# A change to a kernel

A Trainium2 kernel in raw Bass. Each change is traced through the code before it is run; then its result is given, and at the end why.

## The inputs

From the reference program:

~~~python
D_MODEL = 1024
BATCH = 1
SEQ = 512
DEPTH = 1
POOL_WINDOWS = (2, 4, 8, 16)
N_POOL_GROUPS = len(POOL_WINDOWS)
POOL_GROUP = D_MODEL // 8
POOL_WIDTH = POOL_GROUP * N_POOL_GROUPS
HEAD_DIM = 64
N_HEADS = D_MODEL // HEAD_DIM
N_KV_GROUPS = 2
HEADS_PER_GROUP = N_HEADS // N_KV_GROUPS
ATTN_WIDTH = N_HEADS * HEAD_DIM
N_NSA_BRANCHES = 3
KV_WIDTH = N_NSA_BRANCHES * 2 * N_KV_GROUPS * HEAD_DIM
CMP_BLOCK = 32
CMP_STRIDE = 16
CMP_HIDDEN = 128
SLC_BLOCK = 64
SLC_TOP_N = 8
WINDOW = 512
Q_BLOCK = 32
ROPE_THETA = 10000.0
SCALE = HEAD_DIM ** -0.5
FORCE_BONUS = 1000.0
NEG_INF = -1e30
N_MERGE = 2
OFF_Q = POOL_WIDTH
OFF_KV = OFF_Q + ATTN_WIDTH
OFF_NSA_G = OFF_KV + KV_WIDTH
OFF_MERGE_G = OFF_NSA_G + N_NSA_BRANCHES * N_HEADS
IN_WIDTH = OFF_MERGE_G + N_MERGE * D_MODEL
D_FF = 2752
CONV_WIDTH = 3
EPS = 1e-6
DEPTH_2 = 2
DA_HEADS = 8
DA_HEAD_DIM = 64
DA_WIDTH = DA_HEADS * 2 * DA_HEAD_DIM
SSD_WIDTH = D_MODEL
SSD_HEAD_DIM = 64
SSD_GROUPS = 2
SSD_STATE = 128
def setup_inputs(seed=0):
    out = dict(first_inputs(seed))
    for name, value in second_inputs(seed + 1).items():
        if name != "x":
            out[name + "_2"] = value
    return out
def setup_inputs(seed=0):
    import zlib
    import numpy as np
    out = dict(_drawn_inputs(seed))
    spreads = {}
    factors = {'q_norm_w': 8.0,
     'k_norm_w': 8.0,
     'cmp_b1': 8.0,
     'conv_b': 3.392,
     'norm_a_2': 3.36,
     'conv_b_a_2': 4.269,
     'ssd_norm_a_2': 5.769,
     'lambda_q1_a_2': 5.325,
     'lambda_k1_a_2': 8.0,
     'subln_a_2': 8.0,
     'norm_c_2': 8.0,
     'b_in_c_2': 6.68,
     'sinks_c_2': 21.776,
     'final_norm_2': 7.983,
     'd_skip_a_2': 8.0}
    for name, (base, spread) in spreads.items():
        noise = np.random.default_rng([zlib.crc32(name.encode()), seed]).standard_normal(out[name].shape)
        drawn = base * np.exp(spread * noise) if base else spread * noise
        out[name] = __import__('jax').numpy.asarray(drawn.astype(out[name].dtype))
    for name, factor in factors.items():
        out[name] = (out[name] * factor).astype(out[name].dtype)
    return out
~~~

## The kernel

This version passes the check below. Parts that the changes do not touch are left out, as marked.

~~~python
from contextlib import ExitStack
import numpy as np
import concourse.bass as bass
from concourse import mybir
F32 = mybir.dt.float32
F32R = mybir.dt.float32r
ACT = mybir.ActivationFunctionType
ALU = mybir.AluOpType
AX = mybir.AxisListType.X
P = 128
S = 512
D = 1024
# ... lines 13 to 15 left out
NEG = -1e30
# ... lines 17 to 33 left out
SSD_H = 16
CH = S // P
# ... lines 36 to 50 left out
def pack_params(a):
# ... lines 52 to 67 left out
        return np.concatenate([v, v], axis=0)
# ... lines 69 to 78 left out
        "convb_g": tiles(cb[:DFF]), "convb_v": value_tiles(cb[DFF:]),
        "norm_a": tiles(a["norm_a_2"]),
        "conv_a": np.concatenate([tiles(a["conv_w_a_2"][0, t]) for t in range(4)], axis=1),
        "convb_a": tiles(a["conv_b_a_2"]),
        "dt_bias": rows(a["dt_bias_a_2"].T), "a_log": rows(a["a_log_a_2"].T),
        "d_skip": tiles(np.repeat(a["d_skip_a_2"][0], HD)),
        "ssd_norm": tiles(a["ssd_norm_a_2"]),
        "lam": rows(np.stack([a["lambda_q1_a_2"][0], a["lambda_k1_a_2"][0],
                              a["lambda_q2_a_2"][0], a["lambda_k2_a_2"][0]], axis=1)),
        "subln": tiles(a["subln_a_2"]), "norm_c": tiles(a["norm_c_2"]),
        "b_q": tiles(b_in[:1024]), "b_k": tiles(b_in[1024:1152]), "b_v": tiles(b_in[1152:1280]), "b_g": tiles(b_in[OFF_G_C:]),
        "sinks": np.tile(a["sinks_c_2"][0][None, :], (P, 1)),
        "final": tiles(a["final_norm_2"]),
    }
# ... lines 93 to 99 stand in the diff
    CCOL[_n] = _o
    _o += _c
NCON = _o
def make_consts():
    f = np.float32
    i = np.arange(P)
    freqs = (f(10000.0) ** (-np.arange(32, dtype=f) / f(32))).astype(f)
    ang = (np.arange(S, dtype=f)[:, None] * freqs[None, :]).astype(f)
    cos = np.cos(ang.astype(np.float64)).T
    sin = np.sin(ang.astype(np.float64)).T
    perm = np.zeros((P, P), f)
    for j in range(P):
        perm[j ^ 32, j] = 1.0
    t = np.arange(S).reshape(TT, P).T
# ... lines 114 to 118 left out
    sel = np.zeros((P, SSD_H, P), f)
    selp = np.zeros((P, 8, P), f)
    for h in range(SSD_H):
        sel[h, h, :] = 1.0
        selp[h, h // 2, 64 * (h % 2):64 * (h % 2) + 64] = 1.0
    c = np.arange(512)
    rel = (c[None, :] - 384) - i[:, None]
    c2 = np.arange(256)
    rel2 = (c2[None, :] - 128) - i[:, None]
    got = {
        "ident": np.eye(P), "ones": np.ones((P, P)), "eps1": np.full((P, 1), EPS1), "eps2": np.full((P, 1), EPS2),
        "halves": (i[:, None] // 64 == np.arange(2)[None, :]).astype(f),
        "maskc": np.where(ok, 0.0, NEG).reshape(P, -1), "keepc": ok.reshape(P, -1).astype(f),
        "cos": np.concatenate([cos] * 4), "sin": np.concatenate([-sin, sin] * 2),
# ... lines 133 to 139 stand in the diff
    return np.ascontiguousarray(np.concatenate([got[n] for n, _ in CONSTS], axis=1), dtype=f)
WEIGHTS = ["w_in", "pool_w", "cmp_w1", "cmp_w2", "w_pool_br", "w_attn_br", "w_o", "w_up", "w_down",
           "w_in_a_2", "w_out_a_2", "w_in_c_2", "w_out_c_2"]
AHEAD = 2
TOTAL_ITEMS = 112
def two_blocks(nc, x, par, con, fin, w, out):
    ctx = ExitStack()
    K = 1024
    base = nc.sbuf_base
    base += -base % 64
    room = nc.sbuf_usable_end - base
    def at(name, offset, shape, dt=F32):
        size = 4 * int(np.prod(shape))
        assert offset + size <= room, (name, offset + size, room)
        return nc.alloc_sbuf_tensor_at(name, [P] + list(shape), dt, offset=base + offset)
    def sem(name):
        return ctx.enter_context(nc.semaphore(name))
    W_RAW, W_HI, W_LO, X_AT, H_HI, H_LO, Y, PAR_AT, CON_AT = (0, 16 * K, 32 * K, 48 * K, 64 * K, 80 * K, 96 * K,
# ... lines 158 to 169 left out
    identr = at("identr", CON_AT + 1024, [128], F32R)
# ... lines 171 to 174 left out
    def pcol_at(name, t, rows=P):
        return parm[0:rows, bass.ds(PCOL[name] + t, 1)]
    bank = [ctx.enter_context(nc.psum_tensor(f"bank{i}", [P, S], F32)) for i in range(8)]
# ... lines 178 to 259 left out
    got_con, got_wrow = sem("got_con"), sem("got_wrow")
# ... lines 261 to 296 left out
    class HalfNorm:
# ... lines 298 to 409 left out
        def spread(self, pe, h):
            pe.wait_ge(n_inv, self.c["inv"] + 2 * h + 2)
            out = bank[(self.a, self.b)[h] + 1]
            for t in range(2 * h, 2 * h + 2):
                mm = pe.transpose(out[:, P * t:P * t + P], rrn[:, t:t + 1].to_broadcast([P, P]), ident[:, :])
# ... lines 415 to 444 left out
    SM = Y + 84 * K + 512
# ... lines 446 to 453 left out
    kcb = at("kcb", SM + 960, [2, 64])
    nm = at("nm", SM + 1472, [2, TT])
    sm = at("sm", SM + 1504, [2, TT])
    rs = at("rs", SM + 896, [2, TT])
    gel = at("gel", SM + 1600, [2, 2, NCMP])
    w2d = at("w2d", SM + 2112, [128])
    w2v = at("w2v", SM + 2624, [64])
    caus = at("caus", SM + 1536, [S])
    oh = at("oh", Y + 32 * K, [KT, S], F32R)
    ol = at("ol", Y, [KT, S], F32R)
    pct = at("pct", SC_AT, [4, S])
    pr = at("pr", SC_AT + 8 * K, [2, 1280])
    vc = at("vc", SC_AT + 18 * K, [2, 4, HD])
    sc_all = at("sc_all", Y, [4 * S])
    sc = [at(f"sc{j}", Y + 2 * K * (3, 0, 1, 2)[j], [TT, 4, 32]) for j in range(4)]
    got_x = [sem(f"got_x{t}") for t in range(TT)]
    got_rope, got_cmp, w_first = sem("got_rope"), sem("got_cmp"), sem("w_first")
    got_caus = sem("got_caus")
    x_root, x_norm, x_turned, x_high, x_low = sem("x_root"), sem("x_norm"), sem("x_turned"), sem("x_high"), sem("x_low")
    xt_turned, xt_done = sem("xt_turned"), sem("xt_done")
    r_z, r_mm, r_inv, r_wide, r_norm, r_done = (sem("r_z"), sem("r_mm"), sem("r_inv"), sem("r_wide"),
                                                sem("r_norm"), sem("r_done"))
    vcz_ready, v_high, v_low, g_gate = sem("vcz_ready"), sem("v_high"), sem("v_low"), sem("g_gate")
    kd_high, kd_low, q_hi, q_lo = sem("kd_high"), sem("kd_low"), sem("q_hi"), sem("q_lo")
    c_win, c_mm, c_gelu, c_out, c_pad = sem("c_win"), sem("c_mm"), sem("c_gelu"), sem("c_out"), sem("c_pad")
    c_cell, c_soft, c_p, c_turn = sem("c_cell"), sem("c_soft"), sem("c_p"), sem("c_turn")
    ROPE = 16 * 9
    r_swap = [sem("r_swap0"), sem("r_swap1")]
    def roped(n):
        return kr[:, n, :] if n < 3 else qt[:, n - 3, :]
    def rope_in(act, n, src, weight):
        p = n % 2
        if n >= 2:
            act.wait_ge(r_done, n - 1)
        act.activation(kw[:, p, :], src, ACT.Copy, scale=weight)
# ... lines 489 to 509 left out
    def wide(act, n):
# ... lines 511 to 513 left out
        act.activation(rwide[:, n % 2, :, :].rearrange("p t (h d) -> p t h d", h=2),
                       rq[:, 8 * n:8 * n + 8].rearrange("p (t h) -> p t h", h=2).unsqueeze(3)
                       .to_broadcast([P, TT, 2, HD]), ACT.Copy).then_inc(r_wide, 1)
# ... lines 517 to 553 left out
    def cmp_in(dve, j, src):
        dve.wait_ge(c_cell, 2 * j + 1)
        dve.wait_ge(c_pad, 3)
        for i in range(TT):
            ins = dve.tensor_tensor(sc[j][:, i, :, 0:NCMP],
                                    src[:, P * i:P * i + P].rearrange("p (h n) -> p h n", n=32)[:, :, 0:NCMP],
                                    mc[:, i:i + 1, :].to_broadcast([P, 4, NCMP]), ALU.add)
        dch(dve, ins)
        dve.sem_inc(c_cell, 1)
    def cmp_sub(dve, j):
        dch(dve, dve.tensor_reduce(cmx[:, :], cmp_cells(j), AX, ALU.max))
        dve.tensor_tensor(cmp_cells(j), cmp_cells(j), cmx[:, :].unsqueeze(2).to_broadcast([P, 16, NCMP]),
# ... lines 566 to 577 left out
    def cmp_prob(dve, j):
        flat_crs = crs[:, :, :].rearrange("p t h -> p (t h)")
        dch(dve, dve.tensor_tensor(cmp_cells(j), cmp_cells(j), flat_crs.unsqueeze(2).to_broadcast([P, 16, NCMP]),
                                   ALU.mult))
        head = sc[j][:, 0, :, 0:NCMP]
        dve.tensor_tensor(head, head, keep[:, 0:1, :].to_broadcast([P, 4, NCMP]), ALU.mult).then_inc(c_p, 1)
# ... lines 584 to 586 left out
    def block1_front():
# ... lines 588 to 592 left out
        def _(sp):
# ... lines 594 to 604 left out
            for dst, name in ((cosr, "cos"), (sinr, "sin"), (halves, "halves"), (ones, "ones")):
                n = dst.shape[1]
                sp.dma_start(dst[:, :], con[:, CCOL[name]:CCOL[name] + n]).then_inc(got_rope, 16)
            for dst, name in ((mc, "maskc"), (keep, "keepc")):
                sp.dma_start(dst[:, :, :], con[:, CCOL[name]:CCOL[name] + TT * NCMP].rearrange(
# ... lines 610 to 625 left out
        def _(pe):
# ... lines 627 to 635 left out
            pe.wait_ge(got_con, CON_K)
# ... lines 637 to 678 left out
            for n in range(KT):
# ... lines 680 to 697 left out
                if n == 1:
# ... lines 699 to 701 left out
                    for a in range(2):
# ... lines 703 to 705 left out
                        mm.then_inc(c_mm, 1)
                if n == 2:
# ... lines 708 to 713 left out
                    mm.then_inc(c_mm, 1)
# ... lines 715 to 723 left out
        def _(act):
            act.dma_start(ident[:, :], con[:, CCOL["ident"]:CCOL["ident"] + 128]).then_inc(got_con, 16)
            act.dma_start(parm[:, :], par).then_inc(got_con, 16)
# ... lines 727 to 734 left out
            act.wait_ge(got_con, CON_K)
            act.activation(identr[:, :], ident[:, :], ACT.Copy)
# ... lines 737 to 796 left out
            for n in range(KT):
                if n == 2:
                    act.wait_ge(c_mm, 2)
# ... lines 800 to 815 left out
        def _(dve):
# ... lines 817 to 877 left out
            for n in range(1, KT):
                if n == 3:
                    dve.wait_ge(c_mm, 3)
# ... lines 881 to 900 left out
        def _(pool):
# ... lines 902 to 910 left out
            pool.wait_ge(c_mm, 2)
            pool.memset(sc_all[:, :], 0.0).then_inc(c_pad, 1)
            for n in range(5, 11):
                rope_swap(pool, n)
                if n == 8:
                    pool.wait_ge(c_mm, 3)
                    pool.memset(caus[:, 0:S - P], 0.0).then_inc(c_pad, 1)
    def windows(eng, a, own=None):
        src = kr[:, 0, :] if a == 0 else vcz[:, :]
        m = src.rearrange("p (m b) -> p b m", b=CMP_STRIDE)
        for half in range(2):
            for odd in range(2):
                for g in range(2):
                    rows, to = slice(HD * g, HD * g + HD), slice(HD * odd, HD * odd + HD)
                    c0 = PCOL["pos"] + 32 * a + 16 * half + odd
                    ins = eng.tensor_tensor(win[to, a, 8 * half:8 * half + 8, NCMP * g:NCMP * g + NCMP],
                                            m[rows, odd::2, half:half + NCMP],
                                            parm[rows, c0:c0 + 15:2].unsqueeze(2).to_broadcast([HD, 8, NCMP]),
# ... lines 929 to 943 left out
    FAR = 3e38
    def masked_least(dve, scores, bias, factor, least, start=FAR):
# ... lines 946 to 956 left out
    p_pad, p_mean, p_landed, g_landed = sem("p_pad"), sem("p_mean"), sem("p_landed"), sem("g_landed")
    gch = Chain("pool_own")
    PIECES = 4 * (PV_T + GATE_T)
    def block1_attention():
# ... lines 961 to 965 left out
            return sum(SHARE[v % len(SHARE)] for v in range(min(u + 1, UNITS)))
        assert done_pieces(UNITS) == PIECES
        def done_tiles(u):
            return done_pieces(u) // 4
        def drained_in(t):
            return min(u for u in range(UNITS + 2) if done_tiles(u - 1) > t)
        def queries_low(eng, p, own):
            eng.wait_ge(q_hi, p + 1)
            for e in range(2):
                rows, other = slice(HD * e, HD * e + HD), slice(HD - HD * e, P - HD * e)
                own(eng, eng.tensor_tensor(qs[other, p % 2, e, :], qt[rows, p, :],
                                           qs[rows, p % 2, e, :].bitcast(F32), ALU.subtract))
            eng.sem_inc(q_lo, 1)
        @block.sync
        def _(sp):
            for j in range(2):
                load_item(sp, n0 + j, 0, full_item(n0 + j, w["w_in"], 0, IC * j))
            sp.wait_ge(c_mm, 3)
            sp.dma_start(caus[:, S - P:S], con[:, CCOL["causal"]:CCOL["causal"] + P]).then_inc(got_caus, 16)
            with sp.Fori(0, KT // 2) as i:
                for j in range(2):
                    load_item(sp, n0 + 2 + j, i, full_item(n0 + 2 + j, w["w_in"], 0, OFF_MG + IC * j + 2 * IC * i))
        @block.gpsimd
        def _(pool):
            pool.wait_ge(c_turn, 2)
            pool.dma_start(rc[:, :, :], con[:, CCOL["rcnt"]:CCOL["rcnt"] + 64].rearrange(
                "p (g n) -> p g n", g=4)).then_inc(p_landed, 16)
            pool.memset(pa[:, :, 0:16], 0.0)
            pool.memset(pu[:, 0:16], 0.0).then_inc(p_pad, 1)
            pool.wait_ge(p_landed, 16)
            pool.wait_ge(p_pad, 1)
            def queries_due(t):
                for p in range(1, NH // 2):
                    if (drained_in(t - 1) if t else -1) <= 4 * p - 3 < drained_in(t):
                        queries_low(pool, p, gch)
            for g, wd in enumerate(POOL_WINDOWS):
                queries_due(g)
                pool.wait_ge(drained, m0 + g + 1)
                if g:
                    pool.wait_ge(spilled, 16 * g)
                src, step, flip = pu, 1, 0
                while step < wd:
                    to = pa[:, flip, :]
                    gch(pool, pool.tensor_tensor(to[:, 16:16 + S], src[:, 16:16 + S], src[:, 16 - step:16 + S - step],
                                                 ALU.add))
                    src, step, flip = to, 2 * step, 1 - flip
                pool.tensor_tensor(stage[:, 0:16], src[:, 16:32], rc[:, g, :], ALU.mult)
# ... lines 1013 to 1185 left out
        def _(dve):
            def maxima(u, rows):
                if u >= 2 and rows[0] == 0:
                    dve.wait_ge(p_exp, 4 * (u - 1))
                for i in rows:
                    dve.wait_ge(s_done, 4 * u + i + 1)
                    masked_least(dve, score_rows(i), caus[:, S - P * (i + 1):S], 1.0,
# ... lines 1193 to 1203 left out
            def low(u, n):
                dve.wait_ge(t_high, 3 * u + n + 1)
                for src, to in turned(n):
                    ins = dve.tensor_tensor(ptl[to], src, pth[to].bitcast(F32), ALU.subtract)
                ins.then_inc(t_low, 1)
            def out_sum(h):
                rows = slice(HD * (h % 2), HD * (h % 2) + HD)
                dve.wait_ge(o_half, h + 1)
                dve.tensor_tensor(osum[rows, :], bank[6][0:HD, :], osum[rows, :], ALU.add).then_inc(o_out, 1)
            def out_low(p):
                if p == 3:
                    dve.wait_ge(p_mean, PV_T)
                if p == NH // 2 - 1:
                    dve.wait_ge(spilled, 16 * (PV_T + GATE_T))
                dve.wait_ge(o_high, p + 1)
                dve.tensor_tensor(ol[:, p, :], osum[:, :], oh[:, p, :].bitcast(F32), ALU.subtract).then_inc(o_low, 1)
            queries_low(dve, 0, dch)
            dve.wait_ge(got_caus, 16)
            dve.wait_ge(c_pad, 4)
            cmp_in(dve, 2, bank[7])
            scale_r(dve, 9)
            rope_out(dve, 10)
            maxima(0, range(TT))
            scale_r(dve, 10)
            cmp_in(dve, 3, bank[5])
            scaled(0)
            split_lo(dve, n0 + 1)
            for u in range(UNITS + 2):
                if 1 <= u <= UNITS:
                    low(u - 1, 0)
                    low(u - 1, 1)
                if u + 1 < UNITS:
                    maxima(u + 1, range(2))
                if u % 2 and u >= 3:
                    out_sum((u - 3) // 2)
# ... lines 1239 to 1274 left out
    def block1_merge():
# ... lines 1276 to 1287 left out
        def _(pool):
# ... lines 1289 to 1295 left out
            pool.dma_start(pm[:, :, :], aside[0:PV_T].rearrange("t p n -> p t n")).then_inc(p_landed, 16)
            pool.dma_start(pw[:, :, :], w["pool_w"].rearrange("g c d -> c g d")).then_inc(p_landed, 16)
            pool.wait_ge(pv_done, UNITS)
            gates(0)
            for i in range(1, MI):
                pool.wait_ge(g_full, AHEAD + 4 * i)
                gates(i)
        @block.tensor
        def _(pe):
            for i in range(MI):
                c = 4 * (i % 2)
                a, b = n0 + 2 * i, n0 + 2 * i + 1
                if i == 0:
                    pe.wait_ge(p_exp, 4 * UNITS)
                elif i > 1:
                    pe.wait_ge(g_pool, AHEAD + 2 * (i - 1))
                item_ready(pe, a)
                if i == 0:
                    for k in range(KT):
                        pe.wait_ge(o_low, k + 1)
                        if k == 5:
                            pe.wait_ge(p_landed, 48)
                            pe.wait_ge(t_low, 3 * UNITS)
                            for g in range(4):
                                if g == 2:
                                    pe.wait_ge(o_out, NH)
                                    pe.wait_ge(drained, m0)
                                pe.matmul(bank[4 + g][:, :], pw[:, g, :], pm[:, g, :], start=True, stop=True) \
                                    .then_inc(p_mm, 1)
                        for t in range(2):
                            mm = passes(pe, bank[c + t][:, :], (whi[:, a % 2, k, P * t:P * t + P],
                                                                wlo[:, a % 2, k, P * t:P * t + P]),
                                        (oh[:, k, :], ol[:, k, :]), k == 0, k == KT - 1)
                            if k == KT - 1:
                                mm.then_inc(tiles, 1)
                else:
                    for t in range(2):
                        tile_of(pe, a, t, bank[c + t][:, :], (oh, ol)).then_inc(tiles, 1)
                item_ready(pe, b)
# ... lines 1335 to 1496 left out
        def gate(act, j, f, rows=slice(0, P), to=slice(0, P)):
            act.wait_ge(f_conv, 4 * f + 2)
            act.activation(cg[to, j, :], cg[rows, j, :], ACT.Silu).then_inc(f_silu, 1)
        def product(dve, j, f, rows=slice(0, P)):
# ... lines 1501 to 1504 left out
        def high(act, j, f, rows=slice(0, P)):
# ... lines 1506 to 1555 left out
    def ffn_down(weight, eps_col):
# ... lines 1557 to 1562 left out
        def _(sp):
            with sp.Fori(0, MI // 2) as i:
                for c in range(2):
                    for part in range(PER):
# ... lines 1567 to 1572 left out
                        else:
                            pr_ = [(s[:, 0:FT - 16, :], v[:, 16:FT, cols]),
                                   (s[:, FT - 16, :], mat[FT * P:DFF, cols].unsqueeze(0).to_broadcast([2, FREST, IC]))]
# ... lines 1576 to 1753 left out
    def diff_values():
# ... lines 1755 to 1782 left out
        def _(act):
            act.wait_ge(drained, m0)
            act.dma_start(dist[:, :], con[:, CCOL["dist"]:CCOL["dist"] + S]).then_inc(got_con, 16)
# ... lines 1786 to 1804 left out
    def diff_attention(m1):
# ... lines 1806 to 1922 left out
        def _(dve):
# ... lines 1924 to 1946 left out
            dve.wait_ge(got_con, CON2)
# ... lines 1948 to 1960 left out
        return q0, lambda pe: values(pe, DA_H - 1), lambda act: out_head(act, DA_H - 1)
    xbc = at("xbc", Y + 64 * K, [12, S])
    xtok = at("xtok", Y + 32 * K, [CH, D])
    btok = at("btok", Y + 48 * K, [CH, 2, P])
    cbt = at("cbt", Y + 52 * K, [2, S])
    xpad = at("xpad", Y + 56 * K, [2, 2, CH, P])
    sqa = at("sqa", Y + 80 * K, [3, S])
    cx = at("cx", SC_AT, [2, S])
    daf = at("daf", SC_AT + 4 * K, [S])
    spx = at("spx", SC_AT + 6 * K, [S])
    dtf = at("dtf", SC_AT + 8 * K, [S])
    csf = at("csf", SC_AT + 10 * K, [S])
    prevt = at("prevt", SC_AT, [CH - 1, D])
    xdec = at("xdec", SC_AT + 12 * K, [2, S])
# ... lines 1975 to 1987 stand in the diff
    zc = at("zc", Y + 8 * K, [S])
    eb = at("eb", Y + 10 * K, [S])
    sqb = at("sqb", Y + 4 * K, [2, S])
    selp = at("selp", Y + 16 * K, [8, P], F32R)
    mtt = at("mtt", Y + 24 * K, [2, S])
    yo = at("yo", Y + 28 * K, [S])
    sz = at("sz", Y + 30 * K, [S])
    ssb = [at("ssb0", Y + 14 * K, [S]), at("ssb1", Y + 48 * K, [S])]
    b_id, b_conv, b_silu = sem("b_id"), sem("b_conv"), sem("b_silu")
    dt_a, cs_done, cs_t, cs_tok, cl_mm, cl_exp = (
        sem("dt_a"), sem("cs_done"), sem("cs_t"), sem("cs_tok"), sem("cl_mm"),
        sem("cl_exp"))
    x_t, x_tok, st_w, st_mm, st_done, cb_mm, cb_done = (
        sem("x_t"), sem("x_tok"), sem("st_w"), sem("st_mm"), sem("st_done"), sem("cb_mm"), sem("cb_done"))
    cs_hi, cs_lo, s_pick = sem("cs_hi"), sem("cs_lo"), sem("s_pick")
    cs_mm, cs_exp, m_done, xp_done, y_mm, y_out = (sem("cs_mm"), sem("cs_exp"), sem("m_done"), sem("xp_done"),
                                                   sem("y_mm"), sem("y_out"))
    LO = 32
    def ssd_inputs(q0, last_values, last_head):
        n0, m0 = new_items(7), new_tiles(13)
        mat = w["w_in_a_2"]
        v = mat.rearrange("(k p) n -> p k n", p=P)
        @block.sync
        def _(sp):
            with sp.Fori(0, 3) as i:
                for j in range(2):
                    load_item(sp, n0 + j, i, full_item(n0 + j, mat, 0, OFF_XBC + IC * j + 2 * IC * i))
            b = n0 + 6
            s_ = wraw[:, b % 2]
            load_item(sp, b, 0, [(s_[:, 0:4, 0:SSD_H], v[:, 0:4, OFF_DT:OFF_DT + SSD_H]),
                                 (s_[:, 4:8, 0:SSD_H], v[:, 4:8, OFF_DT:OFF_DT + SSD_H])])
        @block.tensor
        def _(pe):
            def tile(t):
                if t % 2 == 0:
                    item_ready(pe, n0 + t // 2)
                pe.wait_ge(drained, m0 - 3 + t)
                tile_of(pe, n0 + t // 2, t % 2, bank[t % 4][:, :], H).then_inc(tiles, 1)
# ... lines 2026 to 2031 left out
            def widen(h):
                if h >= 3:
                    pe.wait_ge(e_prod, AHEAD + q0 + h - 2)
                spread(pe, bank[5 + h % 3], lambda t: rra[:, t, h:h + 1].to_broadcast([P, P])).then_inc(a_spread, 1)
# ... lines 2036 to 2066 left out
            for k in range(KT):
                for part in H:
                    mm = pe.matmul(bank[4][0:LO + SSD_H, :], whi[:, (n0 + 6) % 2, k, 0:LO + SSD_H], part[:, k, :],
# ... lines 2070 to 2072 left out
        def _(act):
# ... lines 2074 to 2083 left out
                act.activation(sga[:, h, :], sga[:, h, :], ACT.Silu).then_inc(e_silu, 1)
            def square(h):
                if h >= 3:
                    act.wait_ge(a_used, h - 2)
                act.activation(sqa[:, h % 3, :], q2[:, h, :], ACT.Square).then_inc(a_sq, 1)
            def high(h):
                act.wait_ge(e_prod, AHEAD + q0 + h + 1)
                act.activation(ah[:, h, :], q2[:, h, :], ACT.Copy).then_inc(e_high, 1)
            act.wait_ge(t_done, T2 + STEPS)
            act.wait_ge(o2_out, DA_H - 1)
            act.wait_ge(drained, m0)
            ach(act, act.activation(pick[:, :], ident[:, 0:SSD_H], ACT.Copy))
            act.activation(pick[LO:LO + SSD_H, :], ident[LO:LO + SSD_H, LO:LO + SSD_H], ACT.Copy)
            for h in range(3):
# ... lines 2098 to 2104 stand in the diff
            gate(4)
            first_tap(1)
            channel(0)
            split_hi(act, n0 + 2)
            for h in range(3, 6):
                square(h)
            first_tap(2)
            channel(1)
            for h in range(5, DA_H):
                gate(h)
            first_tap(3)
            channel(2)
            split_hi(act, n0 + 3)
            square(6)
# ... lines 2119 to 2151 left out
            ach(act, act.activation(spx[0:SSD_H, :], daf[0:SSD_H, :], ACT.Abs))
            ach(act, act.activation(spx[0:SSD_H, :], spx[0:SSD_H, :], ACT.Exp, scale=-1.0))
            ach(act, act.activation(spx[0:SSD_H, :], spx[0:SSD_H, :], ACT.Ln, bias=ones[0:SSD_H, 0:1]))
            act.activation(na[0:SSD_H, :], pcol("a_log", rows=SSD_H), ACT.Exp).then_inc(dt_a, 1)
            split_hi(act, n0 + 8)
        @block.vector
        def _(dve):
# ... lines 2159 to 2222 left out
            dve.tensor_tensor(whi[:, dt, :, LO:LO + SSD_H], wraw[:, dt, :, 0:SSD_H],
                              whi[:, dt, :, 0:SSD_H].bitcast(F32), ALU.subtract).then_inc(w_lo_done, 1)
# ... lines 2225 to 2233 left out
            dch(dve, dve.tensor_scalar(daf[0:SSD_H, :], bank[4][0:SSD_H, :], pcol("dt_bias", rows=SSD_H), None,
                                       ALU.add))
            dve.tensor_tensor(daf[0:SSD_H, :], bank[4][LO:LO + SSD_H, :], daf[0:SSD_H, :], ALU.add).then_inc(drained, 1)
            split_lo(dve, n0 + 8)
            dve.wait_ge(dt_a, 1)
            dch(dve, dve.scalar_tensor_tensor(out=dtf[0:SSD_H, :], in0=daf[0:SSD_H, :], scalar=0.0,
                                              in1=spx[0:SSD_H, :], op0=ALU.max, op1=ALU.add))
            dch(dve, dve.tensor_scalar(daf[0:SSD_H, :], dtf[0:SSD_H, :], na[0:SSD_H, :], -1.0, ALU.mult, ALU.mult))
            for c in range(CH):
                cs = slice(P * c, P * c + P)
                ins = dve.tensor_tensor_scan(csf[0:SSD_H, cs], ones[0:SSD_H, :], daf[0:SSD_H, cs], 0.0,
# ... lines 2245 to 2248 left out
    def residual_states(ready):
# ... lines 2250 to 2260 left out
        def _(pe):
            def tile(t):
                if t % 2 == 0:
                    item_ready(pe, n0 + t // 2)
                if t >= 2:
                    pe.wait_ge(drained, m0 + t - 1)
                tile_of(pe, n0 + t // 2, t % 2, bank[PROJ_A[t]][:, :], (ah, al), ready=ready if t == 0 else None) \
                    .then_inc(tiles, 1)
            def turn(t):
                if t >= 3:
                    pe.wait_ge(x_tok, t - 2)
                for c in range(CH):
# ... lines 2273 to 2289 left out
            for g in range(2):
                for c in range(CH):
# ... lines 2292 to 2298 left out
            for c in range(CH):
                cs = slice(P * c, P * c + P)
                pe.transpose(bank[4][:, SSD_H * c:SSD_H * c + SSD_H], csf[0:SSD_H, cs], ident[0:SSD_H, 0:SSD_H])
                mm = pe.transpose(bank[4][:, 64 + SSD_H * c:64 + SSD_H * c + SSD_H], dtf[0:SSD_H, cs],
                                  ident[0:SSD_H, 0:SSD_H])
# ... lines 2304 to 2307 left out
            pe.matmul(bank[4][:, 128:192], ident[:, P - 1:P].to_broadcast([P, P]),
                      cst[:, :, :].rearrange("p c h -> p (c h)"), start=True, stop=True).then_inc(cl_mm, 1)
            tile(4)
            pe.wait_ge(x_tok, 10)
            pe.wait_ge(cb_done, 2)
            state(0)
            state(1)
            tile(5)
            state(2)
            state(3)
            tile(6)
            state(4)
            state(5)
            tile(7)
        @block.scalar
        def _(act):
            def token_rows(t):
                act.wait_ge(x_t, t + 1)
                src = bank[5 + t % 3][:, :].rearrange("p (c n) -> p c n", c=CH)
                dst = xtok[:, :, P * t:P * t + P] if t < 8 else btok[:, :, t - 8, :]
# ... lines 2328 to 2334 stand in the diff
            act.wait_ge(cs_done, 1)
            act.activation(cshl[0:SSD_H, :], csf[0:SSD_H, :], ACT.Copy).then_inc(cs_hi, 1)
            for t in range(3, 6):
                token_rows(t)
            split_hi(act, n0 + 2)
            for t in range(6, 9):
                token_rows(t)
            split_hi(act, n0 + 3)
            token_rows(9)
            act.wait_ge(st_w, 1)
            act.activation(dec[:, :, :], bank[4][:, 128:192].rearrange("p (c h) -> p c h", c=CH), ACT.Exp) \
                .then_inc(cl_exp, 1)
            ach(act, act.activation(wdec[:, :, :], wdec[:, :, :], ACT.Exp))
            act.sem_inc(cl_exp, 1)
# ... lines 2349 to 2351 left out
        def _(dve):
# ... lines 2353 to 2356 left out
            def weighted(n):
# ... lines 2358 to 2361 left out
                dve.tensor_tensor(hv(xdec[:, n % 2, :]), hv(xtok[:, c, gs_]),
                                  wdec[:, c, 8 * g:8 * g + 8].unsqueeze(2).to_broadcast([P, 8, HD]), ALU.mult) \
                    .then_inc(st_w, 1)
            def passed(n):
                c, g = n // 2, n % 2
                gs_ = slice(512 * g, 512 * g + 512)
                dve.wait_ge(st_mm, n + 1)
                if c:
                    dve.wait_ge(st_done, n - 1)
                    dch(dve, dve.tensor_tensor(hv(prevt[:, c, gs_]), hv(prevt[:, c - 1, gs_]),
                                               dec[:, c, 8 * g:8 * g + 8].unsqueeze(2).to_broadcast([P, 8, HD]),
                                               ALU.mult))
                    dve.tensor_tensor(prevt[:, c, gs_], prevt[:, c, gs_], bank[2 + g][:, :], ALU.add) \
                        .then_inc(st_done, 1)
                else:
                    dve.tensor_copy(prevt[:, 0, gs_], bank[2 + g][:, :]).then_inc(st_done, 1)
            add(0)
            dve.wait_ge(cs_hi, 1)
            dve.tensor_tensor(cshl[LO:LO + SSD_H, :], csf[0:SSD_H, :], cshl[0:SSD_H, :].bitcast(F32),
                              ALU.subtract).then_inc(cs_lo, 1)
# ... lines 2382 to 2388 stand in the diff
            t4 = lambda a: bank[4][:, a:a + 64].rearrange("p (c h) -> p c h", c=CH)
            dve.tensor_copy(cst[:, :, :], t4(0))
            dve.tensor_copy(dtt[:, :, :], t4(64))
            dch(dve, dve.tensor_scalar(ncst[:, :, :], t4(0), -1.0, None, ALU.mult))
            dve.sem_inc(cs_tok, 1)
            add(3)
            split_lo(dve, n0 + 3)
            dve.wait_ge(cl_mm, 1)
            dch(dve, dve.tensor_tensor(wdec[:, :, :], t4(128), ncst[:, :, :], ALU.add))
            dve.sem_inc(st_w, 1)
            dve.wait_ge(cl_exp, 2)
            dch(dve, dve.tensor_tensor(wdec[:, :, :], wdec[:, :, :], dtt[:, :, :], ALU.mult))
            dve.wait_ge(x_tok, 8)
            weighted(0)
# ... lines 2403 to 2420 left out
    rtb = at("rtb", S3 + 1792, [2, TT])
    rrb = at("rrb", S3 + 1824, [2, TT])
    hfb = at("hfb", SC_AT + 14 * K, [2, S])
    z_silu, z_prod, z_sq, z_add, z_sum, z_inv, z_spread, z_full, z_high, z_low = (
        sem(n_) for n_ in ("z_silu", "z_prod", "z_sq", "z_add", "z_sum", "z_inv", "z_spread", "z_full",
                           "z_high", "z_low"))
    def ssd_core():
        n0, m0 = new_items(4), new_tiles(KT)
        @block.sync
        def _(sp):
            with sp.Fori(0, 2) as i:
                for j in range(2):
                    load_item(sp, n0 + j, i, full_item(n0 + j, w["w_in_a_2"], 0, OFF_Z + IC * j + 2 * IC * i))
        @block.tensor
        def _(pe):
            def sums(t):
                if t:
# ... lines 2438 to 2446 stand in the diff
                pe.wait_ge(m_done, 2 * t + 2)
                pe.wait_ge(xp_done, 2 * t + 2)
                if t >= 2:
                    pe.wait_ge(y_out, t - 1)
                a, b = bank[4 + t % 2], bank[6 + t % 2]
                for c in range(CH):
                    cs = slice(P * c, P * c + P)
                    for e in range(2):
                        pe.matmul(a[:, cs], xpad[:, t % 2, e, c, :], mtt[:, e, cs], start=(e == 0), stop=(e == 1))
                for c in range(1, CH):
                    cs = slice(P * c, P * c + P)
                    mm = pe.matmul(b[:, cs], prevt[:, c - 1, P * t:P * t + P], xbc[:, 10 + t // 4, cs],
                                   start=True, stop=True)
                mm.then_inc(y_mm, 1)
# ... lines 2461 to 2466 left out
            def group_spread(g):
                pe.wait_ge(z_inv, 2 * g + 2)
                spread(pe, bank[6 + g], lambda t: rrb[:, g, t:t + 1].to_broadcast([P, P])).then_inc(z_spread, 1)
            pe.wait_ge(cs_lo, 1)
# ... lines 2471 to 2488 left out
        def _(act):
# ... lines 2490 to 2497 left out
                               scale=2.0 / D).then_inc(z_inv, 1)
            def high(k):
                act.wait_ge(z_full, k + 1)
                act.activation(bh[:, k, :], hfb[:, k % 2, :], ACT.Copy).then_inc(z_high, 1)
            act.wait_ge(st_done, 6)
            act.activation(selq[:, :].rearrange("p (e n) -> p e n", e=2),
                           pick[:, 0:2].bitcast(F32).unsqueeze(2).to_broadcast([P, 2, HD]), ACT.Copy).then_inc(s_pick, 1)
            act.wait_ge(tiles, 2 * n0)
            for e in range(2):
                act.activation(selp[:, :, HD * e:HD * e + HD],
                               pick[:, e:SSD_H:2].bitcast(F32).unsqueeze(2).to_broadcast([P, 8, HD]),
                               ACT.Copy).then_inc(s_pick, 1)
            for t in range(8):
                act.wait_ge(cs_mm, t + 1)
                if t:
                    act.wait_ge(m_done, 2 * t)
                for e in range(2):
                    for c in range(CH):
                        cs = slice(P * c, P * c + P)
                        act.activation(lm[:, e, cs], bank[e][:, cs], ACT.Exp,
                                       bias=ncst[:, c, 2 * t + e:2 * t + e + 1]).then_inc(cs_exp, 1)
                if t:
                    act.wait_ge(y_out, t)
                act.activation(eb[:, :], bank[2][:, :], ACT.Exp).then_inc(cs_exp, 1)
                act.wait_ge(tiles, 2 * n0 + t + 1)
                if t >= 2:
                    act.wait_ge(z_prod, t - 1)
                if t % 2 == 0:
                    act.activation(zc[:, :], bank[3][:, :], ACT.Copy).then_inc(drained, 1)
                    if t:
                        square(t - 2)
                        square(t - 1)
                    continue
                act.activation(sz[:, :], bank[3][:, :], ACT.Silu).then_inc(drained, 1)
# ... lines 2532 to 2541 left out
                high(k)
                if k == 4:
                    split_hi(act, n0 + 5)
        @block.gpsimd
        def _(pool):
            pool.wait_ge(cs_tok, 1)
            pool.wait_ge(x_tok, 8)
            for t in range(8):
                if t >= 2:
                    pool.wait_ge(y_mm, t - 1)
                for e in range(2):
                    h = 2 * t + e
                    pool.tensor_tensor(xpad[:, t % 2, e, :, HD * e:HD * e + HD], xtok[:, :, HD * h:HD * h + HD],
                                       dtt[:, :, h:h + 1].to_broadcast([P, CH, HD]), ALU.mult).then_inc(xp_done, 1)
        @block.vector
        def _(dve):
            def masked(t):
                for e in range(2):
# ... lines 2560 to 2566 stand in the diff
                a, b = bank[4 + t % 2], bank[6 + t % 2]
                if t:
                    dve.wait_ge(y_out, t)
                dve.tensor_tensor(yo[:, P:S], b[:, P:S], eb[:, P:S], ALU.mult)
                dch(dve, dve.scalar_tensor_tensor(out=xbc[:, t, :], in0=xbc[:, t, :], scalar=pcol("d_skip", t),
                                                  in1=a[:, :], op0=ALU.mult, op1=ALU.add))
                dve.tensor_tensor(xbc[:, t, P:S], xbc[:, t, P:S], yo[:, P:S], ALU.add).then_inc(y_out, 1)
            def add(t):
                g = t // 4
                dve.wait_ge(z_sq, t + 1)
                if t % 4 == 0:
                    dve.tensor_copy(ssb[g][:, :], sqb[:, t % 2, :]).then_inc(z_add, 1)
                else:
                    dve.wait_ge(z_add, t)
# ... lines 2581 to 2585 left out
                    dve.wait_ge(z_silu, t // 2 + 1)
                dve.wait_ge(y_out, t + 1)
                dve.tensor_tensor(xbc[:, t, :], xbc[:, t, :], (sz if t % 2 else zc)[:, :], ALU.mult) \
                    .then_inc(z_prod, 1)
            def inverse(g):
                dve.wait_ge(z_inv, 2 * g + 1)
                dve.reciprocal(rrb[:, g, :], rtb[:, g, :]).then_inc(z_inv, 1)
            def full(k):
                dve.wait_ge(z_spread, k // 4 + 1)
                if k >= 2:
                    dve.wait_ge(z_low, k - 1)
                dve.scalar_tensor_tensor(out=hfb[:, k % 2, :], in0=xbc[:, k, :], scalar=pcol("ssd_norm", k),
                                         in1=bank[6 + k // 4][:, :], op0=ALU.mult, op1=ALU.mult).then_inc(z_full, 1)
            def low(k):
                dve.wait_ge(z_high, k + 1)
                dve.tensor_tensor(bl[:, k, :], hfb[:, k % 2, :], bh[:, k, :].bitcast(F32),
                                  ALU.subtract).then_inc(z_low, 1)
            for t in range(8):
                masked(t)
                if t % 2 == 0:
                    if t:
                        add(t - 2)
                        add(t - 1)
                    combine(t)
                else:
                    prod(t - 1)
                    combine(t)
                    prod(t)
                    if t < 7:
                        split_lo(dve, n0 + 2 + t // 2)
            inverse(0)
            add(6)
            full(0)
            add(7)
            full(1)
            low(0)
# ... lines 2622 to 2654 left out
    def window_kv():
        n0, m0 = new_items(1), new_tiles(2)
        @block.sync
        def _(sp):
            load_item(sp, n0, 0, full_item(n0, w["w_in_c_2"], 0, OFF_KV_C))
            sp.wait_ge(z_low, KT)
            sp.dma_start(dist3[:, :], con[:, CCOL["dist2"]:CCOL["dist2"] + 256]).then_inc(got_con, 16)
# ... lines 2662 to 2690 left out
    def window_attention():
# ... lines 2692 to 2699 left out
        def _(sp):
            for j in range(2):
                load_item(sp, b0 + j, 0, full_item(b0 + j, w["w_in_c_2"], 0, 2 * IC + IC * j))
            sp.dma_start(wrow[:, :], fin.to_broadcast([P, D])).then_inc(got_wrow, 16)
# ... lines 2704 to 2707 left out
        def _(pool):
# ... lines 2709 to 2716 left out
            pool.wait_ge(got_con, CON4)
# ... lines 2718 to 2968 left out
    def final_rows(mat, rhs, ready):
# ... lines 2970 to 3050 left out
        def _(dve):
# ... lines 3052 to 3062 left out
            def row(n):
# ... lines 3064 to 3066 left out
                dve.tensor_tensor(orow[:, t0:t1, P * k:P * k + P], src,
                                  wrow[:, P * k:P * k + P].unsqueeze(1).to_broadcast([P, t1 - t0, P]),
# ... lines 3069 to 3120 left out
def kernel(**inputs):
# ... lines 3122 to 3124 left out
    arrays = {"x": np.asarray(inputs["x"])[0], "par": pack_params(inputs), "con": make_consts(),
# ... lines 3126 to 3135 left out
~~~

## The check

Each version is built for the chip and then run in the instruction-level simulator with its race detector on. The run must end, and the outputs must be finite and agree with the reference within bounds. A version can fail by a data race, a semaphore race, a deadlock, NaN or inf, wrong values, a read of memory that it has not written, or a refusal by the build. The simulator fills memory that was never written with NaN and refuses most reads of bytes that still belong to an earlier tile.

## Change 1, to the kernel above

~~~diff
--- before.py
+++ after.py
@@ -93,7 +93,7 @@
     return np.ascontiguousarray(np.concatenate([got[n] for n, _ in PARAMS], axis=1), dtype=f)
 CONSTS = [("ident", 128), ("ones", 128), ("eps1", 1), ("eps2", 1), ("halves", 2), ("maskc", 4 * NCMP), ("keepc", 4 * NCMP),
           ("cos", 512), ("sin", 512), ("perm", 128), ("blk", 128),
-          ("causal", 128), ("rcnt", 4 * 16), ("causal_t", 512), ("sel", SSD_H * 128), ("selp", 8 * 128),
+          ("causal", 128), ("rcnt", 4 * 16), ("causal_t", 128), ("sel", SSD_H * 128), ("selp", 8 * 128),
           ("dist", 512), ("dist2", 256)]
 CCOL, _o = {}, 0
 for _n, _c in CONSTS:
@@ -133,7 +133,7 @@
         "perm": perm, "blk": (i[:, None] // 64 == i[None, :] // 64).astype(f),
         "causal": np.where(i[None, :] <= i[:, None], 0.0, NEG),
         "rcnt": rc.reshape(P, -1),
-        "causal_t": np.tile(np.where(i[None, :] >= i[:, None], 0.0, NEG), (1, 4)),
+        "causal_t": (i[None, :] >= i[:, None]).astype(f),
         "sel": sel.reshape(P, -1), "selp": selp.reshape(P, -1),
         "dist": np.where(rel <= 0, rel, NEG), "dist2": np.where((rel2 <= 0) & (rel2 > -WIN2), rel2, NEG),
     }
@@ -1975,13 +1975,13 @@
     lm = at("lm", SC_AT + 12 * K, [2, S])
     cshl = at("cshl", SC_AT + 16 * K, [S], F32R)
     S3 = SC_AT + 18 * K
-    cautf = at("cautf", S3, [P])
+    landed_t = at("landed_t", S3, [P])
     cst = at("cst", S3, [CH, SSD_H])
     dtt = at("dtt", S3 + 256, [CH, SSD_H])
     ncst = at("ncst", S3 + 512, [CH, SSD_H])
     dec = at("dec", S3 + 768, [CH, SSD_H])
     wdec = at("wdec", S3 + 1024, [CH, SSD_H])
-    caut = at("caut", S3 + 1280, [P], F32R)
+    keep_t = at("keep_t", S3 + 1280, [P])
     selq = at("selq", S3 + 768, [P], F32R)
     na = at("na", S3 + 1856, [1])
     pick = at("pick", S3 + 1888, [SSD_H], F32R)
@@ -2098,7 +2098,7 @@
                 gate(h)
                 square(h)
             act.wait_ge(tiles, 2 * n0 + 1)
-            act.dma_start(cautf[:, :], con[:, CCOL["causal_t"]:CCOL["causal_t"] + P]).then_inc(got_con, 16)
+            act.dma_start(landed_t[:, :], con[:, CCOL["causal_t"]:CCOL["causal_t"] + P]).then_inc(got_con, 16)
             first_tap(0)
             last_head(act)
             gate(3)
@@ -2328,7 +2328,7 @@
                 act.activation(dst, src, ACT.Copy).then_inc(x_tok, 1)
             act.wait_ge(ready[0], ready[1] + KT)
             act.wait_ge(got_con, CON3)
-            act.activation(caut[:, :], cautf[:, :], ACT.Copy)
+            act.activation(keep_t[:, :], landed_t[:, :], ACT.Copy)
             ach(act, act.activation(cshl[:, :], ident[:, 0:1].to_broadcast([P, S]), ACT.Copy, scale=0.0))
             for t in range(3):
                 token_rows(t)
@@ -2382,7 +2382,11 @@
             add(1)
             for g in range(2):
                 dve.wait_ge(cb_mm, g + 1)
-                dve.tensor_copy(cbt[:, g, :], bank[2 + g][:, :]).then_inc(cb_done, 1)
+                if g == 0:
+                    dve.wait_ge(x_tok, 1)
+                dve.tensor_tensor(cbt[:, g, :].rearrange("p (c n) -> p c n", c=CH),
+                                  bank[2 + g][:, :].rearrange("p (c n) -> p c n", c=CH),
+                                  keep_t[:, :].unsqueeze(1).to_broadcast([P, CH, P]), ALU.mult).then_inc(cb_done, 1)
             split_lo(dve, n0 + 2)
             add(2)
             dve.wait_ge(cs_t, 1)
@@ -2438,9 +2442,7 @@
                     pe.wait_ge(cs_exp, 9 * t)
                 for e in range(2):
                     pe.matmul(bank[e][:, :], pick[:, 2 * t + e:2 * t + e + 1].to_broadcast([P, P]), cshl[:, :],
-                              start=True, stop=False)
-                    pe.matmul(bank[e][:, :].rearrange("p (c n) -> p c n", c=CH), identr[:, :],
-                              caut[:, :].unsqueeze(1).to_broadcast([P, CH, P]), start=False, stop=True)
+                              start=True, stop=True)
                 pe.wait_ge(s_pick, 3 if t else 1)
                 pe.matmul(bank[2][:, :], selp[:, t, :] if t else selq[:, :], cshl[:, :], start=True, stop=True).then_inc(cs_mm, 1)
             def outputs(t):
@@ -2560,7 +2562,8 @@
                     dve.wait_ge(cs_exp, 9 * t + 4 * e + 4)
                     if t:
                         dve.wait_ge(y_mm, t)
-                    dve.tensor_tensor(mtt[:, e, :], lm[:, e, :], cbt[:, t // 4, :], ALU.mult).then_inc(m_done, 1)
+                    dve.scalar_tensor_tensor(out=mtt[:, e, :], in0=lm[:, e, :], scalar=FAR, in1=cbt[:, t // 4, :],
+                                             op0=ALU.min, op1=ALU.mult).then_inc(m_done, 1)
             def combine(t):
                 dve.wait_ge(y_mm, t + 1)
                 dve.wait_ge(cs_exp, 9 * t + 9)
~~~

### Trace

1. The hunks in order.
   - `CONSTS`: `causal_t` shrinks from 512 to 128 columns, so later `CCOL` offsets drop by 384.
   - `make_consts`: `causal_t` becomes a 0/1 array of shape [128,128].
   - Allocations: `cautf` becomes `landed_t` at S3. `caut` (F32R) becomes `keep_t` (F32) at S3+1280.
   - `ssd_inputs`, act: the DMA target is renamed.
   - `residual_states`, act: the copy now fills `keep_t`.
   - `residual_states`, dve: the copy from bank 2+g to `cbt` becomes a multiply by `keep_t`, with a new wait on `x_tok` for g=0.
   - `ssd_core`, pe: the mask matmul is removed and the first matmul gets `stop=True`.
   - `masked`: the product becomes min with `FAR`, then multiply.

2. Constant layout. Does each array's width match its entry? `(i[None, :] >= i[:, None])` is 128 by 128 and the entry says 128. `sel` keeps 16*128 columns and `selp` 8*128. `CCOL` accumulates from the same list that the concatenation walks, so `dist` and `dist2` move together with their data. The DMA reads `CCOL["causal_t"] + P`, which is exactly the new width. No other printed line reads `causal_t`. Whether an unseen line does is not shown.

3. Storage. `landed_t` covers S3 to S3+512, over `cst` and `dtt`, as `cautf` did. `keep_t` covers S3+1280 to S3+1792. `wdec` ends at S3+1280, `selq` runs from S3+768 to S3+1280, `rtb` starts at S3+1792 and `na` at S3+1856. None of these overlaps `keep_t`, and the byte sizes are unchanged.

4. Who fills `landed_t`, and when is it read? The act queue issues the DMA with `.then_inc(got_con, 16)`, and `act.wait_ge(got_con, CON3)` stands in front of the copy. The number of increments on `got_con` is unchanged. The later overwrite of these bytes by `dve.tensor_copy(cst...)` follows `dve.wait_ge(cs_t, 1)`. It also follows the `cs_hi` wait of step 5, which is behind the ACT copy.

5. `keep_t` crosses from ACT to DVE, and its copy carries no increment. Can DVE read it early? On act the order is: `keep_t` copy, `cshl` clear with `ach`, `token_rows(0..2)` each incrementing `x_tok`, `wait_ge(cs_done, 1)`, then the `cshl` write incrementing `cs_hi`. ScalarE is a strict FIFO queue, as the Trainium skill's page "TensorE: Matmul & The Clock Gate" says. Later completed ACT work therefore stands behind the copy, and the chained wait on the clear separates them further. DVE runs `add(0)`, `dve.wait_ge(cs_hi, 1)`, the `cs_lo` write, `add(1)`, then `cb_mm` and `x_tok >= 1`. The increments of `cs_hi` and `x_tok` it waits for are attached to activations issued after the copy. The read is ordered.

6. Could the new `x_tok` wait close a cycle? `x_tok` 1 needs `x_t` 1 from PE's `turn(0)`, and `turn` waits on `x_tok` only from t=3. DVE has already passed `cs_hi >= 1`, which act issues only after `token_rows(0)`, (1) and (2). So those three activations were already issued, with their `x_t` waits met, before DVE reaches the new wait. `x_tok` 1 depends on nothing after that point. No deadlock comes from it. `x_tok` has one printed incrementer, in `token_rows`, and the threshold 1 is its first increment.

7. Legality of the new multiply. It has one PSUM input, `bank[2 + g]`, and one SBUF input, `keep_t`, broadcast with step 0 over 4 chunks. The output is `cbt` in SBUF. The Trainium skill's page "PSUM — Partial Sum Buffer" allows a VectorE instruction at most one tensor input from PSUM, and that holds. Shapes are [128,4,128] on all three. `cb_done` is still incremented once per g and PE's `cb_done >= 2` is still met.

8. Orientation. Previously `causal_t` was 0 where free index >= partition and NEG elsewhere, added to bank e inside each chunk. Now the factor is 1 in exactly those places. `lm[k, q]` = exp(cs[q] − cs[k]) through `bias=ncst[...]`, with `mtt` = `lm` times `cbt` elementwise. Moving a 0/1 factor onto `cbt` gives the same product where kept. `cbt` is reused for t//4 = 0 and 1, and the mask does not depend on the head. Its only printed reader is `masked`.

9. PE side. Trip t=0: bank 0 gets head 0 and bank 1 head 1, each with a single matmul of 512 columns, `start=True, stop=True`. At t=3 the picks are columns 6 and 7, and at t=7 columns 14 and 15. No group is left open. The removed matmul had no wait or increment of its own. `cs_mm` is incremented on the following matmul into bank 2, and the Trainium skill states that matmuls complete in program order. Since PE no longer reads S3+1280, no hazard is added there.

10. Overflow. Without the mask, entries with q < k hold exp(cs[k] to cs[q] gap), a positive exponent. `daf` is −dt·exp(a_log) and the scan runs over 128 tokens, so the gap can exceed 88 and `lm` can become +Inf. Does this reach a product as inf·0? `scalar=FAR` with `op0=ALU.min` gives 3e38, and 3e38 times the masked ±0 of `cbt` is 0. `FAR = 3e38` is bound in `two_blocks` before `ssd_core` and lies below the fp32 maximum. Kept entries have exponent at most about 0, so min leaves them alone. The exp input is finite, so no NaN enters the min. The Trainium skill does not say that an infinite ScalarE result is an error, and the check's wording requires finite outputs. A checker that rejects an infinite intermediate would stop at the ACT write of `lm`. That remains the open risk.

11. The `masked` instruction itself. It has two SBUF fp32 inputs starting at partition 0, an immediate scalar, and output `mtt` in fp32. That is the same form as other `scalar_tensor_tensor` calls here. It keeps its waits `cs_exp` 9t+4e+4 and `y_mm` t. At t=0, e=0 it needs 4, the four chunk exponentials of head 0. At t=7, e=1 it needs 71. It still increments `m_done` once per e, so PE's 2t+2 is met. `cbt` was written in the earlier block, many completed DVE instructions before.

12. Weighing. Every ordering, shape and mask check closes. The riskiest new access is DVE's read of `keep_t`, closed by `dve.wait_ge(cs_hi, 1)` together with `dve.wait_ge(x_tok, 1)`. The remaining doubt is the infinite value that `lm` may hold for masked positions, which the min with `FAR` clears before any product. The forecast is that the version passes, with NaN/inf detection as the main alternative.

Verdict before the run: it passes the check (chance of passing: 73 in 100).

### Result

The version produced NaN or inf.

~~~text
NonfiniteError: dt.float32@bank0_set+128:[[512, 128], [1, 128]]_acted has 137 nonfinite elements, 0.836181640625%
~~~

## Trying a fix

Step 10 already names this fault. The message's 137 nonfinite `_acted` elements, 0.836 percent of 128 by 128, come from the Exp on `bank0` at +128, chunk c=1 of e=0. The exponent must be bounded before Exp; `FAR` in `masked` comes too late.

~~~diff
--- before.py
+++ after.py
@@ -2517,6 +2517,10 @@
                     for c in range(CH):
                         cs = slice(P * c, P * c + P)
-                        act.activation(lm[:, e, cs], bank[e][:, cs], ACT.Exp,
-                                       bias=ncst[:, c, 2 * t + e:2 * t + e + 1]).then_inc(cs_exp, 1)
+                        ins = act.activation(lm[:, e, cs], bank[e][:, cs], ACT.Abs,
+                                             bias=ncst[:, c, 2 * t + e:2 * t + e + 1])
+                    ach(act, ins)
+                    for c in range(CH):
+                        cs = slice(P * c, P * c + P)
+                        act.activation(lm[:, e, cs], lm[:, e, cs], ACT.Exp, scale=-1.0).then_inc(cs_exp, 1)
                 if t:
                     act.wait_ge(y_out, t)
~~~

Kept exponents are at most zero apart from rounding, so exp(-|x|) equals the old factor there; masked ones stay at most 1 and meet the zero of `cbt`. `cs_exp` still rises nine times per trip, the wait on `m_done` still guards `lm`, and no wait on another engine is added. The new in-place read is covered by `ach` on the last Abs. The open risks are the unprinted `ach` and an Abs with a pointer bias. Chance of passing: 87 in 100.

The patched version passed the check.

The run confirms that bounding the exponent before `ACT.Exp` removes the nonfinite values and that `ach` and an `ACT.Abs` with a pointer bias work here; the patched version was not run on a chip. It cures the fault and keeps the change. It gives up one activation pass per head, with four more activations and an `ach` wait. `FAR` in `masked` is now redundant, a hunk no run tested alone. A clamp on VectorE of the exponent, with its bias added, before Exp should bound it as well.

## Why change 1 failed

The check lists "NaN or inf" among the failures without limiting it to outputs, so a value on the way counts too. Before the change, the removed matmul added NEG where q < k, and Exp gave 0 there.

On a chip (not run) the failing version is likely sound: min brings +Inf to 3e38, and the masked zeros of `cbt` make 0. This is the code's arithmetic, not a measurement.

The trace in hindsight. Step 10 is where the forecast went wrong. It derived the overflow and named the ACT write of `lm`, then wrote "the check's wording requires finite outputs" and left the rest as an open risk. The added min is itself a sign that `lm` was expected to overflow. Step 10 also did not look at the input factors or estimate dt·exp(a_log) summed over up to 127 steps; "can exceed 88" was left untested.

Step 12 carried the same reading into the verdict. Steps 5 and 6 hold: the patched version leaves the `keep_t` read and its waits as they were, and it passed.

To carry over. When a mask moves from before an exponential to after it, work out the exponent at the masked positions. If it can overflow, a later min or zero factor does not help against a check that rejects nonfinite values on the way.
